# Row maxima of the global attention: reduction, buffering and the sign row of the keys

A Trainium2 kernel in raw Bass, reviewed for correctness before it was run.

## The reference

~~~python
import jax, jax.numpy as jnp
from jax import lax
import numpy as np
D_MODEL = 1024
BATCH = 1
SEQ = 2048
DEPTH = 1
HEAD_DIM = 64
N_HEADS = D_MODEL // HEAD_DIM
N_HEADS_A = N_HEADS // 2
N_KV_A = N_HEADS_A // 4
N_HEADS_B = N_HEADS - N_HEADS_A
N_KV_B = N_HEADS_B // 4
D_FF = 4 * D_MODEL
GRID_W = 64
BLOCK = 128
WINDOW = 128
N_BUCKETS = 32
MAX_DISTANCE = 128
ROPE_THETA = 10000.0
EPS = 1e-6
NEG_INF = -1e30
IN_WIDTHS = (N_HEADS_A * HEAD_DIM, N_KV_A * HEAD_DIM, N_KV_A * HEAD_DIM,
             N_HEADS_B * HEAD_DIM, N_KV_B * HEAD_DIM, N_KV_B * HEAD_DIM)
IN_TOTAL = sum(IN_WIDTHS)
kernel_name = "hybrid_axial_global_window_sink_encoder"
def rmsnorm(x, g):
    xf = x.astype(jnp.float32)
    y = xf * lax.rsqrt(jnp.mean(xf * xf, axis=-1, keepdims=True) + EPS)
    return (y * g.astype(jnp.float32)).astype(x.dtype)
def _rope_half(x, ang):
    cos = jnp.cos(ang).astype(x.dtype)
    sin = jnp.sin(ang).astype(x.dtype)
    x1, x2 = jnp.split(x, 2, axis=-1)
    return jnp.concatenate([x1 * cos - x2 * sin, x2 * cos + x1 * sin], axis=-1)
def axial_rope(x, row, col):
    half = HEAD_DIM // 2
    nf = half // 2
    freqs = ROPE_THETA ** (-jnp.arange(nf, dtype=jnp.float32) / nf)
    ang_r = row.astype(jnp.float32)[:, None] * freqs[None, :]
    ang_c = col.astype(jnp.float32)[:, None] * freqs[None, :]
    return jnp.concatenate([_rope_half(x[..., :half], ang_r),
                            _rope_half(x[..., half:], ang_c)], axis=-1)
def t5_bucket(rel):
    nb = N_BUCKETS // 2
    ret = (rel > 0).astype(jnp.int32) * nb
    n = jnp.abs(rel)
    max_exact = nb // 2
    nf = jnp.maximum(n, 1).astype(jnp.float32)
    large = max_exact + (jnp.log(nf / max_exact) / np.float32(np.log(MAX_DISTANCE / max_exact))
                         * (nb - max_exact)).astype(jnp.int32)
    large = jnp.minimum(large, nb - 1)
    return ret + jnp.where(n < max_exact, n, large)
def global_axial_gqa(q, k, v, gq, gk):
    bsz, s_len = q.shape[0], q.shape[1]
    rows = s_len // GRID_W
    row = jnp.repeat(jnp.arange(rows, dtype=jnp.int32), GRID_W)
    col = jnp.tile(jnp.arange(GRID_W, dtype=jnp.int32), rows)
    q = rmsnorm(q, gq).transpose(0, 2, 1, 3)
    k = rmsnorm(k, gk).transpose(0, 2, 1, 3)
    v = v.transpose(0, 2, 1, 3)
    q = axial_rope(q, row, col)
    k = axial_rope(k, row, col)
    grp = N_HEADS_A // N_KV_A
    nblk = s_len // BLOCK
    qb = jnp.moveaxis(q.reshape(bsz, N_KV_A, grp, nblk, BLOCK, HEAD_DIM), 3, 0)
    scale = HEAD_DIM ** -0.5
    def one_block(qblk):
        s = jnp.einsum('bkgqd,bksd->bkgqs', qblk, k).astype(jnp.float32) * scale
        p = jax.nn.softmax(s, axis=-1).astype(v.dtype)
        return jnp.einsum('bkgqs,bksd->bkgqd', p, v)
    o = lax.map(one_block, qb)
    return o.transpose(1, 0, 4, 2, 3, 5).reshape(bsz, s_len, N_HEADS_A * HEAD_DIM)
def window_sink_gqa(q, k, v, sink, rel_table):
    bsz, s_len = q.shape[0], q.shape[1]
    grp = N_HEADS_B // N_KV_B
    nblk = s_len // BLOCK
    span = 3 * BLOCK
    qb = jnp.moveaxis(q.transpose(0, 2, 1, 3).reshape(bsz, N_KV_B, grp, nblk, BLOCK, HEAD_DIM), 3, 0)
    pad = ((0, 0), (0, 0), (BLOCK, BLOCK), (0, 0))
    kp = jnp.pad(k.transpose(0, 2, 1, 3), pad)
    vp = jnp.pad(v.transpose(0, 2, 1, 3), pad)
    a = jnp.arange(BLOCK, dtype=jnp.int32)
    c = jnp.arange(span, dtype=jnp.int32)
    rel = c[None, :] - BLOCK - a[:, None]
    band = jnp.abs(rel) <= WINDOW
    bias = rel_table[t5_bucket(rel)]
    bias = bias.transpose(2, 0, 1).reshape(N_KV_B, grp, BLOCK, span).astype(jnp.float32)
    sink_l = sink.reshape(N_KV_B, grp, 1).astype(jnp.float32)
    scale = HEAD_DIM ** -0.5
    def one_block(args):
        qblk, n = args
        start = n * BLOCK
        kblk = lax.dynamic_slice_in_dim(kp, start, span, axis=2)
        vblk = lax.dynamic_slice_in_dim(vp, start, span, axis=2)
        kpos = start - BLOCK + c
        valid = band & ((kpos >= 0) & (kpos < s_len))[None, :]
        s = jnp.einsum('bkgqd,bksd->bkgqs', qblk, kblk).astype(jnp.float32) * scale + bias
        s = jnp.where(valid, s, NEG_INF)
        m = jnp.maximum(jnp.max(s, axis=-1), sink_l)
        p = jnp.exp(s - m[..., None])
        denom = jnp.sum(p, axis=-1) + jnp.exp(sink_l - m)
        w = (p / denom[..., None]).astype(vblk.dtype)
        return jnp.einsum('bkgqs,bksd->bkgqd', w, vblk)
    o = lax.map(one_block, (qb, jnp.arange(nblk, dtype=jnp.int32)))
    return o.transpose(1, 0, 4, 2, 3, 5).reshape(bsz, s_len, N_HEADS_B * HEAD_DIM)
def setup_inputs(seed: int = 0) -> dict:
    key = jax.random.key(seed)
    ks = jax.random.split(key, 16)
    f32 = jnp.float32
    def gain(k, shape):
        return 1.0 + 0.02 * jax.random.normal(k, shape, f32)
    return {
        "x": jax.random.normal(ks[0], (BATCH, SEQ, D_MODEL), f32),
        "w_in": jax.random.normal(ks[1], (DEPTH, D_MODEL, IN_TOTAL), f32) * D_MODEL ** -0.5,
        "w_o": jax.random.normal(ks[2], (DEPTH, D_MODEL, D_MODEL), f32) * D_MODEL ** -0.5,
        "g_pre_mix": gain(ks[3], (DEPTH, D_MODEL)),
        "g_post_mix": gain(ks[4], (DEPTH, D_MODEL)),
        "q_norm_a": gain(ks[5], (DEPTH, HEAD_DIM)),
        "k_norm_a": gain(ks[6], (DEPTH, HEAD_DIM)),
        "sink_b": 0.5 * jax.random.normal(ks[7], (DEPTH, N_HEADS_B), f32),
        "rel_bias": 0.5 * jax.random.normal(ks[8], (N_BUCKETS, N_HEADS_B), f32),
        "g_pre_ffn": gain(ks[9], (DEPTH, D_MODEL)),
        "w_ffn_up": jax.random.normal(ks[10], (DEPTH, D_MODEL, D_FF), f32) * D_MODEL ** -0.5,
        "w_ffn_down": jax.random.normal(ks[11], (DEPTH, D_FF, D_MODEL), f32) * D_FF ** -0.5,
        "g_post_ffn": gain(ks[12], (DEPTH, D_MODEL)),
    }
def reference(x, w_in, w_o, g_pre_mix, g_post_mix, q_norm_a, k_norm_a, sink_b, rel_bias,
              g_pre_ffn, w_ffn_up, w_ffn_down, g_post_ffn):
    bsz, s_len, _ = x.shape
    split_idx = [int(i) for i in np.cumsum(IN_WIDTHS)[:-1]]
    for l in range(DEPTH):
        h = rmsnorm(x, g_pre_mix[l])
        proj = h @ w_in[l]
        qa, ka, va, qb, kb, vb = jnp.split(proj, split_idx, axis=-1)
        qa = qa.reshape(bsz, s_len, N_HEADS_A, HEAD_DIM)
        ka = ka.reshape(bsz, s_len, N_KV_A, HEAD_DIM)
        va = va.reshape(bsz, s_len, N_KV_A, HEAD_DIM)
        qb = qb.reshape(bsz, s_len, N_HEADS_B, HEAD_DIM)
        kb = kb.reshape(bsz, s_len, N_KV_B, HEAD_DIM)
        vb = vb.reshape(bsz, s_len, N_KV_B, HEAD_DIM)
        out_a = global_axial_gqa(qa, ka, va, q_norm_a[l], k_norm_a[l])
        out_b = window_sink_gqa(qb, kb, vb, sink_b[l], rel_bias)
        mix = jnp.concatenate([out_a, out_b], axis=-1) @ w_o[l]
        x = x + rmsnorm(mix, g_post_mix[l])
        h = rmsnorm(x, g_pre_ffn[l])
        u = jax.nn.relu(h @ w_ffn_up[l])
        f = (u * u) @ w_ffn_down[l]
        x = x + rmsnorm(f, g_post_ffn[l])
    return x
_drawn_inputs = setup_inputs
def setup_inputs(seed=0):
    import zlib
    import numpy as np
    out = dict(_drawn_inputs(seed))
    spreads = {}
    factors = {'g_post_mix': 10.369,
     'q_norm_a': 8.0,
     'k_norm_a': 8.0,
     'sink_b': 64.0,
     'g_pre_ffn': 37.899,
     'g_post_ffn': 59.894}
    for name, (base, spread) in spreads.items():
        noise = np.random.default_rng([zlib.crc32(name.encode()), seed]).standard_normal(out[name].shape)
        drawn = base * np.exp(spread * noise) if base else spread * noise
        out[name] = __import__('jax').numpy.asarray(drawn.astype(out[name].dtype))
    for name, factor in factors.items():
        out[name] = (out[name] * factor).astype(out[name].dtype)
    return out
~~~

## The kernel before

This version passed the check below.

Parts that the change does not touch are left out, as marked.

~~~python
from contextlib import ExitStack
import numpy as np
import concourse.bass as bass
from concourse import mybir
F32 = mybir.dt.float32
F32R = mybir.dt.float32r
ACT = mybir.ActivationFunctionType
ALU = mybir.AluOpType
AX = mybir.AxisListType.X
P = 128
D = 1024
SEQ = 2048
FF = 4 * D
HD = 64
HEADS = D // HD
NG = 2
GRP = 4
KT = D // P
NT = SEQ // P
IN_TOTAL = 1536
WINDOW = 128
SPAN = 3 * P
N_BUCKETS = 32
MAX_DISTANCE = 128
GRID_W = 64
ROPE_THETA = 10000.0
EPS = 1e-6
NEG_INF = -1e30
SCALE = HD ** -0.5
QB = 512
NB = 512
FC = FF // P
CH = 512
NC = SEQ // CH
# ... lines 35 to 56 left out
def make_alloc(nc, ctx):
    def sb(name, shape, dt=F32):
        return ctx.enter_context(nc.sbuf_tensor(name, shape, dt))
    def ps(name, shape):
        return ctx.enter_context(nc.psum_tensor(name, shape, F32))
    def sem(name):
        return ctx.enter_context(nc.semaphore(name))
# ... lines 64 to 68 left out
def project(nc, a, scratch):
    with ExitStack() as ctx:
# ... lines 71 to 106 left out
        def sem(name):
            scratch["project_sems"].append(ctx.enter_context(nc.semaphore(name)))
# ... lines 109 to 252 left out
        def _(dve):
            def variance(t, s):
                dve.wait_ge(ss_ready, t + 1)
                at_least(dve, rstd_ready, t - 1)
                nc.vector.tensor_scalar(var[:, s:s + 1], ss[:, s:s + 1], 1.0 / D, EPS, ALU.mult, ALU.add).then_inc(var_made, 1)
            def normalise(t, s):
                dve.wait_ge(rstd_ready, t + 1)
                at_least(dve, xt_done, t - 1)
                nc.vector.scalar_tensor_tensor(out=xn[:, s], in0=x_in[:, s], scalar=rstd[:, s:s + 1], in1=g_pre[:],
                                               op0=ALU.mult, op1=ALU.mult).then_inc(xn_made, 1)
            def xt_low(t, s):
                dve.wait_ge(xt_hi_made, t + 1)
# ... lines 265 to 276 left out
            dve.wait_ge(gains_in, 16 * 12)
            nc.vector.tensor_scalar(gain[:, 0:8], gain[:, 0:8], SCALE, None, ALU.mult)
            def split(hi, lo, value):
                nc.vector.tensor_copy(hi.bitcast(F32R), value)
                nc.vector.drain()
                return nc.vector.tensor_tensor(lo, value, hi, ALU.subtract)
            def tile(t, s, p):
# ... lines 284 to 289 left out
                qk = heads_view(proj[:, s, 0:640], 10)
                nc.vector.tensor_tensor(tmp[:], qk, qk, ALU.mult)
                nc.vector.drain()
                nc.vector.tensor_reduce(head_ss[:], tmp[:], AX, ALU.add)
                nc.vector.drain()
                nc.vector.tensor_scalar(head_var[:], head_ss[:], 1.0 / HD, EPS, ALU.mult, ALU.add).then_inc(head_var_made, 1)
                if not known(t, NT - 2):
                    normalise(t + 2, s)
# ... lines 298 to 303 left out
                dve.wait_ge(head_rstd_ready, t + 1)
                nc.vector.tensor_tensor(rot[:], qk, spread(head_rstd[:].unsqueeze(2), [P, 10, HD]), ALU.mult)
                nc.vector.drain()
                nc.vector.tensor_tensor(rot[:], rot[:], gain[:], ALU.mult)
                nc.vector.drain()
                ct = cos[:, bass.ds(t, 1)] if not isinstance(t, int) else cos[:, t:t + 1]
# ... lines 310 to 314 left out
                for j in range(2):
                    nc.vector.tensor_tensor(tv[:, :, :, j], rv[:, :, :, 1 - j],
                                            spread(sp_[:, :, :, j], [P, 10, 2, 16]), ALU.mult)
                nc.vector.drain()
                nc.vector.tensor_tensor(rot[:], rot[:], spread(ct, [P, 10, HD]), ALU.mult)
                nc.vector.drain()
                nc.vector.tensor_tensor(rot[:], rot[:], tmp[:], ALU.add)
# ... lines 322 to 365 left out
                    return
                chunk(t, s, 0)
                if not known(t, NT - 1):
                    turn(t + 1, 1 - s)
                if not (isinstance(t, int) and t < 2):
                    turn_qk(t - 2, s, 1)
                chunk(t, s, 1)
                chunk(t, s, 2)
                turn_qk(t - 1, 1 - s, 0)
            sweep(pe, NT // 2, tile)
            turn_qk(NT - 2, 0, 1)
            for b in (1, 0):
                turn_qk(NT - 1, 1, b)
def local_queries(eng, scratch, tile, rows, n, landed):
    b, g = n // NG, n % NG
    heads = slice(8 + GRP * g, 8 + GRP * (g + 1))
    slot = tile[0:rows.stop - rows.start, n % 4]
    eng.dma_start(slot.bitcast(F32).rearrange("p (h c) -> p h c", h=GRP),
                  scratch["q_t"].rearrange("h p (t c) -> t p h c", c=P)[b][rows, heads]).then_inc(landed, 16)
def attend_global(nc, a, scratch):
    ITER = GRP * (SEQ // QB)
    TOTAL = NG * ITER
    UNITS = NT // 2
    HC = SEQ // QB
    QT = QB // P
    PAIRS = QT * SEQ // (2 * NB)
    LAG = 2
    SLOTS = 4
    QS = 4
    EARLY = 3
    BY_ADDS = UNITS - 1
    ADDS = BY_ADDS
    ONE_LOW, ONE_HIGH = HD, HD + 32
    with ExitStack() as ctx:
        sb, ps, sem = make_alloc(nc, ctx)
        kt = sb("kt", [P, NG, 2, SEQ], F32R)
        v = sb("v", [P, NT, NG, 2 * HD], F32R)
        v_one = sb("v_one", [P, NT, NG, 2 * HD], F32R)
        q_all = sb("q_all", [P, QS, QB], F32R)
        q_max = sb("q_max", [P, QS, QB], F32R)
        p_hi = sb("p_hi", [P, SLOTS, 2 * QB], F32R)
        p_lo = sb("p_lo", [P, SLOTS, 2 * QB], F32R)
        p_sum = sb("p_sum", [P, 2, 2 * QB])
        part_max = sb("part_max", [P, QT, PAIRS // QT])
        row_max = sb("row_max", [P, QT])
        neg_max = sb("neg_max", [P, 2, QT], F32R)
        o_a = sb("o_a", [P, 2, QB])
        o_b = sb("o_b", [P, 2, QB])
        o_down = sb("o_down", [P, 2, QB])
        o_half = sb("o_half", [P, QB])
        o_sum = sb("o_sum", [P, 2, QB])
        ones_high = sb("g_ones_high", [P, 2 * HD])
        ones_low = sb("g_ones_low", [P, 2 * HD], F32R)
        table = sb("table", [N_BUCKETS + 1, 8])
        onehot = sb("onehot", [N_BUCKETS + 1, 512])
        bias_row = sb("bias_row_sb", [8, 512])
        wkt, wq_all, wq_one = scratch["wkt"], scratch["wq_all"], scratch["wq_one"]
        p_all = scratch["up_first"][:].rearrange("p (s k) c -> p s (k c)", s=2)
        s_ps = ps("s_ps", [P, 4, NB])
        m_ps = ps("m_ps", [P, 2, NB])
        oa_ps = ps("oa_ps", [P, NB])
        ob_ps = ps("ob_ps", [P, NB])
        filled = sem("g_filled")
        tables_in = sem("g_tables_in")
        row_product, row_ready, row_spread = sem("g_row_product"), sem("g_row_ready"), sem("g_row_spread")
        local_filled, local_loaded = sem("g_local_filled"), sem("g_local_loaded")
        k_loaded = [[sem(f"g_k_loaded{g}{c}") for c in range(2)] for g in range(NG)]
        k_low_loaded = [sem(f"g_k_low_loaded{g}") for g in range(NG)]
        v_loaded = [sem(f"g_v_loaded{g}") for g in range(NG)]
        v_copied = sem("g_v_copied")
        q_loaded = [sem(f"g_q_loaded{s}") for s in range(QS)]
        max_product, max_reduced = sem("g_max_product"), sem("g_max_reduced")
        max_ready = sem("g_max_ready")
        max_placed = [sem(f"g_max_placed{s}") for s in range(2)]
        scores_ready, p_hi_ready, probs_ready = sem("g_scores_ready"), sem("g_p_hi_ready"), sem("g_probs_ready")
        p_lo_ready, added = sem("g_p_lo_ready"), sem("g_added")
        high_used, low_used, sum_used = sem("g_high_used"), sem("g_low_used"), sem("g_sum_used")
        oa_kept, ob_kept = sem("g_oa_kept"), sem("g_ob_kept")
        shifted = [sem(f"g_shifted{s}") for s in range(2)]
        summed = sem("g_summed")
        den_stored = [sem(f"g_den_stored{s}") for s in range(2)]
        o_stored = [sem(f"g_o_stored{s}") for s in range(2)]
        def pair_of(n, u):
            return n + (2 if u >= UNITS - EARLY else 1), (u + EARLY) % UNITS
        def first_bank(m):
            return (m_ps, s_ps[:, 0:2], s_ps[:, 2:4])[m % 3][:, 0:2]
        q_chunks = scratch["q_t"].rearrange("h p (c q) -> h c p q", q=QB)
        o_chunks = scratch["o_t"].rearrange("h p (c q) -> h c p q", q=QB)
        def load_k_low(eng, g):
            eng.dma_start(kt[0:HD, g, 1].bitcast(F32), scratch["k_t"][g, HD:2 * HD]).then_inc(k_low_loaded[g], 16)
        def load_v(eng, g):
            eng.dma_start(v[:, :, g].bitcast(F32), scratch["v_glob"][:, :, g].rearrange("t p c -> p t c")).then_inc(v_loaded[g], 16)
        block = ctx.enter_context(nc.Block())
        @block.sync
        def _(sp):
            def load_q(n):
                at_least(sp, scores_ready, UNITS * (n - QS + 1))
                sp.dma_start(q_all[:, n % QS].bitcast(F32), q_chunks[n // HC, n % HC]).then_inc(q_loaded[n % QS], 16)
                sp.dma_start(q_max[0:HD, n % QS].bitcast(F32), q_chunks[n // HC, n % HC, HD:2 * HD]).then_inc(q_loaded[n % QS], 16)
            def load_k(g):
                for c in range(2):
                    cols = slice(c * 2 * NB, (c + 1) * 2 * NB)
                    for half in (slice(0, HD), slice(HD, 2 * HD)):
                        sp.dma_start(kt[half, g, 0, cols].bitcast(F32), scratch["k_t"][g, 0:HD, cols]).then_inc(k_loaded[g][c], 16)
            def place_max(n):
                sp.wait_ge(max_ready, n + 1)
                for t in range(QT):
                    row = q_max[HD:HD + 1, n % QS, t * P:(t + 1) * P].bitcast(F32)
                    sp.dma_start(row.unsqueeze(2), neg_max[:, n % 2, t:t + 1].bitcast(F32)).then_inc(max_placed[n % 2], 16)
            def shift(n):
                s = n % 2
                sp.wait_ge(oa_kept, n + 1)
                at_least(sp, summed, n - 1)
                sp.dma_start(o_down[0:HD, s], o_a[HD:2 * HD, s]).then_inc(shifted[s], 16)
                sp.wait_ge(ob_kept, n + 1)
                sp.dma_start(scratch["den"][0, n:n + 1], o_b[ONE_LOW:ONE_LOW + 1, s]).then_inc(den_stored[s], 16)
                if n > 0:
                    sp.dma_start(scratch["den"][1, n - 1:n], o_b[ONE_HIGH:ONE_HIGH + 1, s]).then_inc(den_stored[s], 16)
            def store(n):
                s = n % 2
                sp.wait_ge(summed, n + 1)
                sp.dma_start(o_chunks[n // HC, n % HC], o_sum[0:HD, s]).then_inc(o_stored[s], 16)
            def load_local_keys(c):
                cols = slice(P + c * SEQ // 4, P + (c + 1) * SEQ // 4)
                from_cols = slice(c * SEQ // 4, (c + 1) * SEQ // 4)
                keys = scratch["k_t"].rearrange("g p n -> p g n")[:, NG:, from_cols]
                for half in (slice(0, HD), slice(HD, 2 * HD)):
                    sp.dma_start(wkt[half, :, 0, cols].bitcast(F32), keys[0:HD]).then_inc(local_loaded, 16)
                sp.dma_start(wkt[0:HD, :, 1, cols].bitcast(F32), keys[HD:]).then_inc(local_loaded, 16)
            load_q(0)
            load_k(0)
            load_q(1)
            load_q(2)
            place_max(0)
            for n in range(TOTAL):
                if n % ITER == 1 and n // ITER + 1 < NG:
                    load_k(n // ITER + 1)
                if n == 2:
                    sp.wait_ge(row_ready, 1)
                    sp.dma_start(scratch["bias"], bias_row[:].unsqueeze(1).to_broadcast([8, P, 512])).then_inc(row_spread, 16)
                if n % ITER == 2 and n // ITER + 1 < NG:
                    load_k_low(sp, n // ITER + 1)
                    load_v(sp, n // ITER + 1)
                if TOTAL - 16 <= n < TOTAL - 12:
                    load_local_keys(n - TOTAL + 16)
                if TOTAL - 12 <= n < TOTAL - 8:
                    for tile, rows in ((wq_all, slice(0, 2 * HD)), (wq_one, slice(HD, 2 * HD))):
                        local_queries(sp, scratch, tile, rows, n - TOTAL + 12, local_loaded)
                if n == TOTAL - 8:
                    sp.dma_start(scratch["sink"][:], a["sink_b"].to_broadcast([P, 8])).then_inc(local_loaded, 16)
                if n + 3 < TOTAL:
                    load_q(n + 3)
                if n > 0:
                    shift(n - 1)
                if n + 1 < TOTAL:
                    place_max(n + 1)
                if n > 0:
                    store(n - 1)
            shift(TOTAL - 1)
            store(TOTAL - 1)
            sp.wait_ge(ob_kept, TOTAL + 1)
            sp.dma_start(scratch["den"][1, TOTAL - 1:TOTAL], o_b[ONE_HIGH:ONE_HIGH + 1, TOTAL % 2]).then_inc(den_stored[TOTAL % 2], 16)
            sp.wait_ge(row_spread, 16)
            sp.wait_ge(local_loaded, 16 * (4 * 3 + 4 * 2 + 1))
            sp.wait_ge(local_filled, 2)
            for s in range(2):
                sp.wait_ge(o_stored[s], 16 * (TOTAL // 2))
                sp.wait_ge(den_stored[s], 32 * (TOTAL // 2))
        @block.gpsimd
        def _(pool):
            nc.gpsimd.memset(table[N_BUCKETS:N_BUCKETS + 1], 1.0).then_inc(filled, 1)
            nc.gpsimd.memset(kt[HD:HD + 1, :, 1, :].bitcast(F32), 1.0).then_inc(filled, 1)
            pool.drain()
            nc.gpsimd.memset(v_one[:, :, :, HD:ONE_HIGH].bitcast(F32), 1.0)
            pool.drain()
            nc.gpsimd.memset(v_one[:, :, :, ONE_HIGH:].bitcast(F32), 0.0).then_inc(filled, 1)
            pool.drain()
            nc.gpsimd.memset(ones_high[:, 0:ONE_HIGH], 0.0)
            pool.drain()
            nc.gpsimd.memset(ones_high[:, ONE_HIGH:], 1.0)
            nc.gpsimd.memset(ones_low[:].bitcast(F32), 0.0)
            pool.drain()
            nc.gpsimd.memset(ones_low[:, ONE_LOW:ONE_HIGH].bitcast(F32), 1.0).then_inc(filled, 1)
            pool.drain()
            nc.gpsimd.memset(wkt[HD:HD + 1, :, 1].bitcast(F32), 0.0)
            nc.gpsimd.memset(wq_one[HD:HD + 1].bitcast(F32), 1.0)
            pool.drain()
            for end in (0, SEQ + P):
                nc.gpsimd.memset(wkt[:, :, 0, end:end + P].bitcast(F32), 0.0)
                nc.gpsimd.memset(wkt[0:HD, :, 1, end:end + P].bitcast(F32), 0.0)
                pool.drain()
                nc.gpsimd.memset(wkt[HD:HD + 1, :, 1, end:end + P].bitcast(F32), NEG_INF).then_inc(local_filled, 1)
                pool.drain()
            def combine(n):
                s = n % 2
                pool.wait_ge(shifted[s], 16 * (n // 2 + 1))
                nc.gpsimd.tensor_tensor(o_half[0:HD], o_a[0:HD, s], o_down[0:HD, s], ALU.add)
                pool.wait_ge(ob_kept, n + 1)
                at_least(pool, o_stored[s], 16 * (n // 2))
                pool.drain()
                nc.gpsimd.tensor_tensor(o_sum[0:HD, s], o_half[0:HD], o_b[0:HD, s], ALU.add).then_inc(summed, 1)
            for n in range(TOTAL):
                s = n % 2
                for u in range(1, BY_ADDS):
                    pool.drain()
                    if u == 1:
                        at_least(pool, sum_used, n - 1)
                    pool.wait_ge(p_hi_ready, UNITS * n + u + 1)
                    first = p_hi[:, (UNITS * n) % SLOTS].bitcast(F32) if u == 1 else p_sum[:, s]
                    nc.gpsimd.tensor_tensor(p_sum[:, s], first, p_hi[:, (UNITS * n + u) % SLOTS].bitcast(F32), ALU.add).then_inc(added, 1)
                    if u == 4 and n > 0:
                        combine(n - 1)
                pool.drain()
                nc.gpsimd.tensor_tensor(p_sum[:, s, 0:QB], p_sum[:, s, 0:QB], p_sum[:, s, QB:], ALU.add).then_inc(added, 1)
            combine(TOTAL - 1)
        @block.scalar
        def _(act):
# ... lines 583 to 590 left out
                act.wait_ge(low_used, UNITS * (n + 1))
                at_least(act, summed, n - 1)
                at_least(act, den_stored[s], 32 * (n // 2) - (16 if s == 0 else 0) if n > 1 else 0)
                nc.scalar.activation(o_b[:, s], ob_ps[:], ACT.Copy).then_inc(ob_kept, 1)
            def exponentials(n, u):
                at = UNITS * n + u
                slot = at % SLOTS
                scored = s_ps[:, 2 * (u % 2):2 * (u % 2) + 2].rearrange("p b c -> p (b c)")
                act.wait_ge(scores_ready, at + 1)
                at_least(act, high_used, at - SLOTS + 1)
                before = at - SLOTS
                if at >= SLOTS and before % UNITS < BY_ADDS:
                    act.wait_ge(added, ADDS * (before // UNITS) + max(before % UNITS, 1))
                nc.scalar.activation(p_hi[:, slot], scored, ACT.Exp).then_inc(p_hi_ready, 1)
                at_least(act, p_lo_ready, at - 1)
                nc.scalar.activation(p_all[:, u % 2], scored, ACT.Exp).then_inc(probs_ready, 1)
            def copy_v(g):
                act.wait_ge(v_loaded[g], 16)
                nc.scalar.activation(v_one[:, :, g, 0:HD], v[:, :, g, 0:HD].bitcast(F32), ACT.Copy).then_inc(v_copied, 1)
            act.dma_start(onehot[:], a["bucket_onehot"]).then_inc(tables_in, 16)
            act.dma_start(table[0:N_BUCKETS], a["rel_bias"]).then_inc(tables_in, 16)
            load_k_low(act, 0)
            load_v(act, 0)
            copy_v(0)
            for n in range(TOTAL):
                for u in range(UNITS):
                    if u == 4 and n % ITER == ITER - 2 and n // ITER + 1 < NG:
                        copy_v(n // ITER + 1)
                    exponentials(n, u)
                    if u == LAG - 1 and n > 0:
                        keep_a(n - 1)
                        keep_b(n - 1)
            keep_a(TOTAL - 1)
            keep_b(TOTAL - 1)
            act.wait_ge(sum_used, TOTAL)
            act.wait_ge(den_stored[TOTAL % 2], 32 * (TOTAL // 2) - 16)
            act.wait_ge(summed, TOTAL - 1)
            nc.scalar.activation(o_b[:, TOTAL % 2], ob_ps[:], ACT.Copy).then_inc(ob_kept, 1)
        @block.vector
        def _(dve):
            def reduce(n, m):
                products = first_bank(m) if n == 0 else m_ps[:]
                dve.wait_ge(max_product, PAIRS * n + m + 1)
                nc.vector.tensor_reduce(part_max[:, m // (PAIRS // QT), m % (PAIRS // QT):m % (PAIRS // QT) + 1],
                                        products.rearrange("p b c -> p (b c)"), AX, ALU.max).then_inc(max_reduced, 1)
                if m == PAIRS - 1:
                    nc.vector.drain()
                    nc.vector.tensor_reduce(row_max[:], part_max[:], AX, ALU.max)
                    nc.vector.drain()
                    at_least(dve, max_placed[n % 2], 16 * QT * (n // 2))
                    nc.vector.tensor_scalar(neg_max[:, n % 2], row_max[:], -1.0, None, ALU.mult).then_inc(max_ready, 1)
            def low(n, u):
                at = UNITS * n + u
                slot = at % SLOTS
                dve.wait_ge(probs_ready, at + 1)
                at_least(dve, low_used, at - SLOTS + 1)
                nc.vector.tensor_tensor(p_lo[:, slot], p_all[:, u % 2], p_hi[:, slot].bitcast(F32), ALU.subtract).then_inc(p_lo_ready, 1)
            dve.wait_ge(row_product, 1)
            nc.vector.tensor_copy(bias_row[:], ob_ps[0:8]).then_inc(row_ready, 1)
            for m in range(PAIRS):
                reduce(0, m)
            for m in range(EARLY):
                reduce(1, m)
            for n in range(TOTAL):
                for u in range(UNITS):
                    if n > 0 or u > 0:
                        low(n if u else n - 1, (u - 1) % UNITS)
                    ahead, m = pair_of(n, u)
                    if ahead < TOTAL:
                        reduce(ahead, m)
            low(TOTAL - 1, UNITS - 1)
        @block.tensor
        def _(pe):
            def max_products(n, m):
                bank = first_bank(m) if n == 0 else m_ps
                t, c = m // (PAIRS // QT), 2 * (m % (PAIRS // QT))
                pe.wait_ge(q_loaded[n % QS], 32 * (n // QS + 1))
                pe.wait_ge(k_loaded[n // ITER][m % (PAIRS // QT)], 32)
                if n == 0:
                    at_least(pe, max_reduced, m - 2)
                elif n == 1 and m == 0:
                    pe.wait_ge(max_reduced, PAIRS)
                else:
                    pe.wait_ge(max_reduced, PAIRS * n + m)
                for e in range(2):
                    last = nc.tensor.matmul(bank[:, e], q_all[:, n % QS, t * P:(t + 1) * P],
                                            kt[:, n // ITER, 0, (c + e) * NB:(c + e + 1) * NB], start=True, stop=True)
                last.then_inc(max_product, 1)
            def scores(n, u):
                at = UNITS * n + u
                g = n // ITER
                if u == 0:
                    pe.wait_ge(max_placed[n % 2], 16 * QT * (n // 2 + 1))
                    pe.wait_ge(k_low_loaded[g], 16)
                if n == 0 and u < 2:
                    pe.wait_ge(filled, 2)
                    pe.wait_ge(max_reduced, PAIRS)
                at_least(pe, probs_ready, at - 1)
                for e in range(2):
                    keys = slice((2 * u + e) * P, (2 * u + e + 1) * P)
                    bank = s_ps[:, 2 * (u % 2) + e]
                    nc.tensor.matmul(bank, kt[:, g, 0, keys], q_all[:, n % QS], start=True, stop=False)
                    last = nc.tensor.matmul(bank, kt[0:HD + 1, g, 1, keys], q_max[0:HD + 1, n % QS], start=False, stop=True)
                last.then_inc(scores_ready, 1)
            def weigh(n, u):
# ... lines 696 to 720 left out
            pe.wait_ge(tables_in, 32)
            pe.wait_ge(filled, 1)
            nc.tensor.matmul(ob_ps[0:8], table[:], onehot[:], start=True, stop=True).then_inc(row_product, 1)
            for m in range(PAIRS):
                max_products(0, m)
            for m in range(EARLY):
                max_products(1, m)
            pe.wait_ge(row_ready, 1)
            pe.wait_ge(filled, 4)
            for n in range(TOTAL):
                for u in range(UNITS):
# ... lines 732 to 751 left out
def attend_window(nc, a, scratch):
    TOTAL = NT * NG
    QS = 4
    SB = 3
    with ExitStack() as ctx:
        sb, ps, sem = make_alloc(nc, ctx)
        kt, q_all, q_one, ident, sink = (scratch[name] for name in ("wkt", "wq_all", "wq_one", "ident", "sink"))
        v_in = sb("wv_in", [P, 2, SPAN // P, HD])
        v = sb("wv", [P, 2, SPAN // P, 2 * HD], F32R)
# ... lines 761 to 764 left out
        minus_one = sb("w_minus_one", [P, GRP])
        row_max = sb("w_row_max", [P, 2, GRP])
        neg_max = sb("w_neg_max", [P, 2, GRP])
        sums = sb("w_sums", [P, 2, GRP])
        sink_gap = sb("w_sink_gap", [P, 2, GRP])
# ... lines 770 to 790 left out
        den_loaded, den_inverted, rden_stored = sem("w_den_loaded"), sem("w_den_inverted"), sem("w_rden_stored")
        scores_done, biased, max_ready = sem("w_scores_done"), sem("w_biased"), sem("w_max_ready")
        exps_done, gap_ready, sink_ready, rden_ready = sem("w_exps_done"), sem("w_gap_ready"), sem("w_sink_ready"), sem("w_rden_ready")
        p_turned, pt_hi_made, pt_lo_made = sem("w_p_turned"), sem("w_pt_hi_made"), sem("w_pt_lo_made")
# ... lines 795 to 847 left out
        def _(pool):
# ... lines 849 to 854 left out
            def gap(n, s):
                pool.wait_ge(max_ready, n + 1)
                at_least(pool, sink_ready, n - 1)
                nc.gpsimd.tensor_tensor(sink_gap[:, s], sink[:, GRP * s:GRP * (s + 1)], neg_max[:, s], ALU.add).then_inc(gap_ready, 1)
            def denominator(n, s):
                at_least(pool, rden_ready, n)
# ... lines 861 to 865 left out
            def split_v(n, s, b):
                pool.wait_ge(v_loaded[s], 16 * (b + 1))
                at_least(pool, weighed, n - 1)
                nc.gpsimd.tensor_tensor(v[:, s, :, 0:HD], v_in[:, s], spread(one[:].unsqueeze(2), [P, SPAN // P, HD]), ALU.mult)
                pool.drain()
                nc.gpsimd.tensor_tensor(v[:, s, :, HD:], v_in[:, s], v[:, s, :, 0:HD].bitcast(F32), ALU.subtract).then_inc(v_split, 1)
# ... lines 872 to 876 left out
            for part in range(2):
                for e in range(2):
                    row = 2 * HD * part // 2 + 32 * e
                    last = nc.gpsimd.memset(scratch["pick"][row:row + 1, e * HD:(e + 1) * HD].bitcast(F32), 1.0)
                    if part == 1 and e == 1:
                        last.then_inc(rd_filled, 1)
# ... lines 883 to 895 left out
        def _(act):
            def exponentials(n, s):
                act.wait_ge(max_ready, n + 1)
                at_least(act, rden_ready, n - 1)
                for h in range(GRP):
                    nc.scalar.activation(probs[:, s, h], probs[:, s, h], ACT.Exp, bias=neg_max[:, s, h:h + 1],
                                         accum_out=sums[:, s, h:h + 1]).then_inc(exps_done, 1)
                act.wait_ge(gap_ready, n + 1)
# ... lines 904 to 923 left out
        def _(dve):
            def bias_and_max(n, s):
# ... lines 926 to 928 left out
                for h in range(GRP):
                    head = GRP * s + h
                    dve.wait_ge(scores_done, GRP * n + h + 1)
                    nc.vector.tensor_tensor_reduce(probs[:, s, h], s_ps[:, (GRP * n + h) % SB, 0:SPAN], bias[:, head], 1.0,
                                                   sink[:, head:head + 1], ALU.add, ALU.max, row_max[:, s, h:h + 1]).then_inc(biased, 1)
                dve.drain()
                nc.vector.tensor_scalar(neg_max[:, s], row_max[:, s], -1.0, None, ALU.mult).then_inc(max_ready, 1)
            def low(n, s):
                dve.wait_ge(pt_hi_made, n + 1)
                at_least(dve, weighed, n - 1)
                nc.vector.tensor_tensor(pt_lo[:, s], pt_ps[:], pt_hi[:, s].bitcast(F32), ALU.subtract).then_inc(pt_lo_made, 1)
            def finish(n, s, b):
                dve.wait_ge(o_turned, n + 1)
                dve.wait_ge(rden_ready, n + 1)
                at_least(dve, stored[s], 16 * b)
                nc.vector.tensor_tensor(o[:, s], ta_ps[:, :, 0:HD], spread(rden[:, s].unsqueeze(2), [P, GRP, HD]),
                                        ALU.mult).then_inc(o_ready, 1)
            def invert_denominators():
                dve.wait_ge(den_loaded, 32)
# ... lines 948 to 968 left out
        def _(pe):
            def scores(n, s, b, h):
# ... lines 971 to 974 left out
                qs = slice(h * P, (h + 1) * P)
                nc.tensor.matmul(s_ps[:, (GRP * n + h) % SB, 0:SPAN], q_all[:, n % QS, qs], kt[:, s, 0, keys], start=True, stop=False)
                nc.tensor.matmul(s_ps[:, (GRP * n + h) % SB, 0:SPAN], q_one[0:HD + 1, n % QS, qs], kt[0:HD + 1, s, 1, keys], start=False, stop=True).then_inc(scores_done, 1)
            def turn_probs(n, s, h):
                if h == 0:
# ... lines 980 to 1022 left out
def mix_heads(nc, a, scratch):
    with ExitStack() as ctx:
# ... lines 1025 to 1168 left out
        def _(dve):
            def scale_heads(t, s):
                dve.wait_ge(scaled, t + 1)
                nc.vector.tensor_tensor(sums[:, s], sums[:, s], scale[:], ALU.mult).then_inc(hn_made, 1)
            def heads_low(t, s):
                dve.wait_ge(ht_hi_made, t + 1)
# ... lines 1175 to 1187 left out
            def normalise(t, s):
                dve.wait_ge(x1_squared, t + 1)
                nc.vector.tensor_scalar(var1[:, s:s + 1], ss1[:, s:s + 1], 1.0 / D, EPS, ALU.mult, ALU.add).then_inc(var1_made, 1)
                dve.wait_ge(rstd1_ready, t + 1)
                at_least(dve, xn_turned, t - 1)
                nc.vector.scalar_tensor_tensor(out=xn[:, s], in0=x1[:, s], scalar=rstd1[:, s:s + 1], in1=g_ffn[:],
                                               op0=ALU.mult, op1=ALU.mult).then_inc(xn_made, 1)
            scale_heads(0, 0)
            heads_low(0, 0)
# ... lines 1197 to 1200 left out
            def tile(t, s, p):
# ... lines 1202 to 1210 left out
                dve.drain()
                nc.vector.tensor_scalar(var[:, s:s + 1], ssum[:, s:s + 1], 1.0 / D, EPS, ALU.mult, ALU.add).then_inc(var_made, 1)
                dve.wait_ge(rstd_ready, t + 1)
                at_least(dve, x1_stored[s], 16 * p)
                nc.vector.scalar_tensor_tensor(out=x1[:, s], in0=pj[:, s].rearrange("p c n -> p (c n)"), scalar=rstd[:, s:s + 1],
                                               in1=g_post[:], op0=ALU.mult, op1=ALU.mult).then_inc(y_made, 1)
                dve.drain()
                dve.wait_ge(x_loaded, 16 * (t + 1))
# ... lines 1219 to 1278 left out
def ffn_up(nc, a, scratch):
    PAIRS = FC // 2
    GROUPS = 2
    TOTAL = GROUPS * PAIRS
    HK = KT // 2
    RING = 11
    BANKS = 8
    A11, S2, A12, S3, S1, A22, S4 = range(7)
    C11, C22, C21, C12 = range(4)
    with ExitStack() as ctx:
# ... lines 1289 to 1319 left out
        def _(sp):
            def load_w(n):
                at_least(sp, w_lo_made, 7 * (n - 1))
                sp.dma_start(w_raw[n % 2][:], w_pairs[n % PAIRS]).then_inc(w_loaded[n % 2], 16)
            def load_t(g, o):
                at_least(sp, product_done, 7 * (PAIRS * g - 1) + o + 1)
                sp.dma_start(t_lo[:, o].bitcast(F32), scratch["t"][o]).then_inc(t_loaded[o], 16)
            def store(n):
                for c, (f, q) in ((C11, (0, 0)), (C22, (1, 1)), (C21, (1, 0)), (C12, (0, 1))):
                    sp.wait_ge(act_made, 4 * n + c + 1)
                    sp.dma_start(act_dram[2 * (n // PAIRS) + q, 2 * (n % PAIRS) + f], s_out[:, n % 2, c]).then_inc(s_stored[n % 2], 16)
            load_w(1)
            for n in range(TOTAL):
                if n + 2 < TOTAL:
                    load_w(n + 2)
                if n % PAIRS == PAIRS - 1 and n + 1 < TOTAL:
                    for o in range(4):
                        load_t(n // PAIRS + 1, o)
                if n > 0:
                    store(n - 1)
                if n % PAIRS == PAIRS - 1 and n + 1 < TOTAL:
                    for o in range(4, 7):
                        load_t(n // PAIRS + 1, o)
            store(TOTAL - 1)
            for s in range(2):
                sp.wait_ge(s_stored[s], 64 * (TOTAL // 2))
        @block.scalar
        def _(act):
# ... lines 1348 to 1372 left out
            for n in range(TOTAL):
                turn = n % PAIRS == PAIRS - 1 and n + 1 < TOTAL
                g = n // PAIRS
                w_high(n + 1, 0)
                keep_p1(n)
# ... lines 1378 to 1397 left out
        def _(dve):
# ... lines 1399 to 1423 left out
            for n in range(TOTAL):
                turn = n % PAIRS == PAIRS - 1 and n + 1 < TOTAL
                g = n // PAIRS
                nc.vector.drain()
                w_sums(n + 1)
# ... lines 1429 to 1461 left out
        def _(pe):
            def product(n, o):
                pe.wait_ge(w_lo_made, 7 * n + o + 1)
                if n % PAIRS == 0:
                    pe.wait_ge(t_made, 7 * (n // PAIRS) + o + 1)
                slot = (7 * n + o) % RING
                for k in range(HK):
# ... lines 1469 to 1485 left out
def ffn_down(nc, a, scratch, out):
    GROUPS = 4
    TOTAL = GROUPS * FC
    TT = NB // P
    SLOTS = 6
    RAW = 3
    LAST = 4
    AHEAD = 2
    with ExitStack() as ctx:
# ... lines 1495 to 1584 left out
        def _(dve):
# ... lines 1586 to 1590 left out
            def finish(j, t):
                n = TT * j + t
                dve.wait_ge(squared, n + 1)
                at_least(dve, rstd_ready, n - TT + 1)
                nc.vector.tensor_scalar(var[:, t:t + 1], ss[:, t:t + 1], 1.0 / D, EPS, ALU.mult, ALU.add).then_inc(var_made, 1)
                dve.wait_ge(rstd_ready, n + 1)
                at_least(dve, out_stored[t], 16 * j)
                nc.vector.scalar_tensor_tensor(out=f[:, t], in0=pr[:, t], scalar=rstd[:, t:t + 1], in1=g_post[:],
                                               op0=ALU.mult, op1=ALU.mult).then_inc(scaled, 1)
                nc.vector.drain()
                dve.wait_ge(x1_loaded, 16 * (j + 1))
# ... lines 1602 to 1638 left out
def build(nc, a, out, kind="Internal"):
    def dram(name, shape):
        return nc.dram_tensor(name, shape, F32, kind=kind).ap()
# ... lines 1642 to 1682 left out
def host_constants():
    freqs = np.float32(ROPE_THETA) ** (-np.arange(16, dtype=np.float32) / np.float32(16))
    pos = np.arange(SEQ)
    ang = np.stack([(pos // GRID_W).astype(np.float32)[:, None] * freqs, (pos % GRID_W).astype(np.float32)[:, None] * freqs], 1)
    c, s = np.cos(ang).astype(np.float32), np.sin(ang).astype(np.float32)
    cos = np.stack([c, c], 2).reshape(SEQ, HD)
# ... lines 1689 to 1699 left out
_INS = ["x", "w_in", "w_o", "g_pre_mix", "g_post_mix", "q_norm_a", "k_norm_a", "sink_b", "rel_bias", "g_pre_ffn",
        "w_ffn_up", "w_ffn_down", "g_post_ffn"]
def launch_inputs(nc, inputs):
    arrays, args = {}, {}
    for name, value in {**{n: inputs[n] for n in _INS}, **host_constants()}.items():
        v = np.ascontiguousarray(value)
        arrays[f"in_{name}"] = v
        args[name] = nc.dram_tensor(f"in_{name}", v.shape, mybir.dt.from_np(v.dtype), kind="ExternalInput").ap()
    return arrays, args
def kernel(**inputs):
# ... lines 1710 to 1713 left out
    out = nc.dram_tensor("out", (1, SEQ, D), F32, kind="ExternalOutput").ap()
# ... lines 1715 to 1718 left out
~~~

## The change

The global attention subtracts each query row's maximum by one extra contraction row in the second score matmul. This version stores the maximum with its own sign and puts -1.0 in the matching row of the keys, so the vector engine no longer negates it in a separate instruction. The final reduction writes straight into a double-buffered float32r `row_max` that the placing DMAs read. `part_max` gets two slots, so the next chunk's partial maxima can follow without another drain.

~~~diff
--- before.py
+++ after.py
@@ -405,11 +405,10 @@
         q_max = sb("q_max", [P, QS, QB], F32R)
         p_hi = sb("p_hi", [P, SLOTS, 2 * QB], F32R)
         p_lo = sb("p_lo", [P, SLOTS, 2 * QB], F32R)
         p_sum = sb("p_sum", [P, 2, 2 * QB])
-        part_max = sb("part_max", [P, QT, PAIRS // QT])
-        row_max = sb("row_max", [P, QT])
-        neg_max = sb("neg_max", [P, 2, QT], F32R)
+        part_max = sb("part_max", [P, 2, QT, PAIRS // QT])
+        row_max = sb("row_max", [P, 2, QT], F32R)
         o_a = sb("o_a", [P, 2, QB])
         o_b = sb("o_b", [P, 2, QB])
         o_down = sb("o_down", [P, 2, QB])
         o_half = sb("o_half", [P, QB])
@@ -470,9 +469,9 @@
             def place_max(n):
                 sp.wait_ge(max_ready, n + 1)
                 for t in range(QT):
                     row = q_max[HD:HD + 1, n % QS, t * P:(t + 1) * P].bitcast(F32)
-                    sp.dma_start(row.unsqueeze(2), neg_max[:, n % 2, t:t + 1].bitcast(F32)).then_inc(max_placed[n % 2], 16)
+                    sp.dma_start(row.unsqueeze(2), row_max[:, n % 2, t:t + 1].bitcast(F32)).then_inc(max_placed[n % 2], 16)
             def shift(n):
                 s = n % 2
                 sp.wait_ge(oa_kept, n + 1)
                 at_least(sp, summed, n - 1)
@@ -533,9 +532,9 @@
                 sp.wait_ge(den_stored[s], 32 * (TOTAL // 2))
         @block.gpsimd
         def _(pool):
             nc.gpsimd.memset(table[N_BUCKETS:N_BUCKETS + 1], 1.0).then_inc(filled, 1)
-            nc.gpsimd.memset(kt[HD:HD + 1, :, 1, :].bitcast(F32), 1.0).then_inc(filled, 1)
+            nc.gpsimd.memset(kt[HD:HD + 1, :, 1, :].bitcast(F32), -1.0).then_inc(filled, 1)
             pool.drain()
             nc.gpsimd.memset(v_one[:, :, :, HD:ONE_HIGH].bitcast(F32), 1.0)
             pool.drain()
             nc.gpsimd.memset(v_one[:, :, :, ONE_HIGH:].bitcast(F32), 0.0).then_inc(filled, 1)
@@ -630,16 +629,14 @@
         def _(dve):
             def reduce(n, m):
                 products = first_bank(m) if n == 0 else m_ps[:]
                 dve.wait_ge(max_product, PAIRS * n + m + 1)
-                nc.vector.tensor_reduce(part_max[:, m // (PAIRS // QT), m % (PAIRS // QT):m % (PAIRS // QT) + 1],
+                nc.vector.tensor_reduce(part_max[:, n % 2, m // (PAIRS // QT), m % (PAIRS // QT):m % (PAIRS // QT) + 1],
                                         products.rearrange("p b c -> p (b c)"), AX, ALU.max).then_inc(max_reduced, 1)
                 if m == PAIRS - 1:
                     nc.vector.drain()
-                    nc.vector.tensor_reduce(row_max[:], part_max[:], AX, ALU.max)
-                    nc.vector.drain()
                     at_least(dve, max_placed[n % 2], 16 * QT * (n // 2))
-                    nc.vector.tensor_scalar(neg_max[:, n % 2], row_max[:], -1.0, None, ALU.mult).then_inc(max_ready, 1)
+                    nc.vector.tensor_reduce(row_max[:, n % 2], part_max[:, n % 2], AX, ALU.max).then_inc(max_ready, 1)
             def low(n, u):
                 at = UNITS * n + u
                 slot = at % SLOTS
                 dve.wait_ge(probs_ready, at + 1)
~~~

## The check

The check is the build for the chip, then a run in the instruction-level simulator with its race detector on. The run must end, and the outputs must be finite and agree with the reference within bounds. The ways it can end:

A. it passes
B. a data race: two accesses to the same memory (SBUF, PSUM or DRAM) that nothing orders, a PSUM bank conflict among them
C. a semaphore race: a wait that different increments can meet, or an increment or clear that is not ordered with a wait and can change what the wait sees
D. deadlock or hang: instructions wait on each other for ever, whether the build finds the cycle, the simulator stops, or the run times out
E. NaN or inf turns up in an output or on the way
F. wrong values: finite, but they differ from the reference by more than the check allows
G. a read of memory that was never written or still holds another tile's data, or an access out of bounds
H. the build refuses the kernel: no space, an operand or instruction that the hardware rules do not allow, or a check of the builder such as low-precision accumulation
I. the chip stops the program with an error

## The review, before the run

**Sizes.** `PAIRS` = 4·2048/1024 = 8, `UNITS` = 8, `EARLY` = 3, `QT` = 4, `TOTAL` = 32. `pair_of` gives (n+1, 3..7) and then (n+2, 0..2), so reductions run in strict order of chunk and pair.

**part_max, read after write.** Eight reductions fill `part_max[:, n % 2]`, two columns for each of four query tiles. The first `nc.vector.drain()` stays between the eighth write and the final reduction. Every element is written before it is read.

**part_max, write after read.** The removed drain used to separate the final reduction's read from the next chunk's first write. Now `reduce(n + 1, 0)` writes the other slot. Slot `n % 2` is written again only by chunk n+2, and the drain at pair 7 of chunk n+1 lies between. The same drain orders the two writes of one slot.

**row_max.** The vector engine writes it and SP reads it by DMA. `.then_inc(max_ready, 1)` now sits on the final reduction, the real producer, still one increment per chunk, and `place_max(n)` waits for n+1. For reuse, `at_least(dve, max_placed[n % 2], 16 * QT * (n // 2))` stands before the write. Each chunk adds 64 to its parity's semaphore, so chunk 2 waits for 64 and chunk 4 for 128, exactly the earlier placements. PE's wait on `max_placed` keeps its count.

**Deadlock.** No wait moved to an earlier chunk and no count changed. The final reduction waits for what the negation waited for. `max_reduced` still rises eight times per chunk.

**Sign.** The second score matmul contracts `kt[0:HD + 1, g, 1, keys]` with `q_max[0:HD + 1, n % QS]`. Row `HD` gave 1·(-max) and now gives -1·max. The memset covers both groups and all 2048 columns. `load_k_low` writes only partitions 0 to 63 of level 1, so it never overwrites the row. The maximum products use level 0 alone. `wkt` and `wq_one` have their own rows and are untouched. The `filled` increment stays on the memset, and PE still waits for 2 before the first scores.

**Numerics.** Rounding to float32r then negating equals negating then rounding if rounding is symmetric, and -1.0 is exact. The exponent's argument should be unchanged.

**Shapes and space.** `part_max[:, n % 2]` is [P, 4, 2]. Reducing its last axis gives [P, 4], matching `row_max[:, n % 2]`. Per partition the three old tensors took 32 + 16 + 32 = 80 bytes and the new two take 64 + 32 = 96. The visible tensors stay within the roughly 208 KiB that the Trainium skill's "SBUF — State Buffer" page gives as usable.

**PSUM.** Bank choice and the `max_product` and `max_reduced` handshakes are unchanged. Scores still wait for all eight first reductions before using `s_ps`.

**Least trusted place.** `nc.vector.tensor_reduce(row_max[:, n % 2], part_max[:, n % 2], AX, ALU.max)` now has a float32r output. The other reductions in view write plain float32 (`head_ss`, `part_max`, the old `row_max`). Float32r outputs in view come from copies, elementwise operations and activations. If the builder's low-precision guard accepts only exact float32 for any reduction, it refuses this line. In favour of it: the element is four bytes wide, and a maximum accumulates no rounding error, so a guard meant for sums has no reason to fire. Nothing in the visible code settles this, so it is the one open suspicion.

Chances: A 63%, B 4%, C 1%, D 1%, E 1%, F 4%, G 1%, H 24%, I 1%.

Forecast: A

## The result

The version passed the check. It also gave the right result on a Trainium2 chip.

## An earlier try

An earlier version of this change failed with a data race:

~~~text
RaceCondition: Single-core race (core 0)
WRITE(part_max) without proper synchronization with prior op READ(part_max) which is DVE instruction #371, but this WRITE is only synchronized with DVE instructions through #370.
Prior Instruction I-4802 : DVE TensorReduce out=[dt.float32r@row_max_set:[[8, 128], [1, 4]]] in=[dt.float32@part_max_set:[[8, 128], [2, 4], [1, 2]]] op=AluOpType.max axis=AxisListType.X  update:S[g_max_ready]++1
Current Instruction I-4804 : DVE TensorReduce wait:S[g_max_product]>=9 out=[dt.float32@part_max_set:[[8, 128], [1, 1]]] in=[dt.float32@m_ps_set:[[1024, 128], [1, 1024]]] op=AluOpType.max axis=AxisListType.X  update:S[g_max_reduced]++1
~~~

From that version to this one:

~~~diff
--- before.py
+++ after.py
@@ -400,19 +400,19 @@
         sb, ps, sem = make_alloc(nc, ctx)
         kt = sb("kt", [P, NG, 2, SEQ], F32R)
         v = sb("v", [P, NT, NG, 2 * HD], F32R)
         v_one = sb("v_one", [P, NT, NG, 2 * HD], F32R)
         q_all = sb("q_all", [P, QS, QB], F32R)
         q_max = sb("q_max", [P, QS, QB], F32R)
         p_hi = sb("p_hi", [P, SLOTS, 2 * QB], F32R)
         p_lo = sb("p_lo", [P, SLOTS, 2 * QB], F32R)
         p_sum = sb("p_sum", [P, 2, 2 * QB])
-        part_max = sb("part_max", [P, QT, PAIRS // QT])
+        part_max = sb("part_max", [P, 2, QT, PAIRS // QT])
         row_max = sb("row_max", [P, 2, QT], F32R)
         o_a = sb("o_a", [P, 2, QB])
         o_b = sb("o_b", [P, 2, QB])
         o_down = sb("o_down", [P, 2, QB])
         o_half = sb("o_half", [P, QB])
         o_sum = sb("o_sum", [P, 2, QB])
         ones_high = sb("g_ones_high", [P, 2 * HD])
         ones_low = sb("g_ones_low", [P, 2 * HD], F32R)
         table = sb("table", [N_BUCKETS + 1, 8])
@@ -624,24 +624,24 @@
             act.wait_ge(sum_used, TOTAL)
             act.wait_ge(den_stored[TOTAL % 2], 32 * (TOTAL // 2) - 16)
             act.wait_ge(summed, TOTAL - 1)
             nc.scalar.activation(o_b[:, TOTAL % 2], ob_ps[:], ACT.Copy).then_inc(ob_kept, 1)
         @block.vector
         def _(dve):
             def reduce(n, m):
                 products = first_bank(m) if n == 0 else m_ps[:]
                 dve.wait_ge(max_product, PAIRS * n + m + 1)
-                nc.vector.tensor_reduce(part_max[:, m // (PAIRS // QT), m % (PAIRS // QT):m % (PAIRS // QT) + 1],
+                nc.vector.tensor_reduce(part_max[:, n % 2, m // (PAIRS // QT), m % (PAIRS // QT):m % (PAIRS // QT) + 1],
                                         products.rearrange("p b c -> p (b c)"), AX, ALU.max).then_inc(max_reduced, 1)
                 if m == PAIRS - 1:
                     nc.vector.drain()
                     at_least(dve, max_placed[n % 2], 16 * QT * (n // 2))
-                    nc.vector.tensor_reduce(row_max[:, n % 2], part_max[:], AX, ALU.max).then_inc(max_ready, 1)
+                    nc.vector.tensor_reduce(row_max[:, n % 2], part_max[:, n % 2], AX, ALU.max).then_inc(max_ready, 1)
             def low(n, u):
                 at = UNITS * n + u
                 slot = at % SLOTS
                 dve.wait_ge(probs_ready, at + 1)
                 at_least(dve, low_used, at - SLOTS + 1)
                 nc.vector.tensor_tensor(p_lo[:, slot], p_all[:, u % 2], p_hi[:, slot].bitcast(F32), ALU.subtract).then_inc(p_lo_ready, 1)
             dve.wait_ge(row_product, 1)
             nc.vector.tensor_copy(bias_row[:], ob_ps[0:8]).then_inc(row_ready, 1)
             for m in range(PAIRS):
~~~

## Which parts matter

Each of these was run through the same check:

- the change without its part at lines 537 to 537 (from `nc.gpsimd.memset(kt[HD:HD + 1, :, 1, :].bitcast(F32), 1.0).then_inc(fi`) of the kernel before: produced NaN or inf ("NonfiniteError: dt.float32@s_ps_set:[[2048, 128], [1, 1024]]_acted has 126835 nonfinite elements, 96.76742553710938%")

## Why

**Reuse of `part_max`.** The old code had two drains per chunk. The second stood between the final reduction, which reads `part_max`, and the negation. It therefore also separated that read from the next chunk's first partial maximum. The change removes the negation and this drain.

The earlier try shows what happens when the drain goes and `part_max` keeps one slot. The detector named a write with `wait:S[g_max_product]>=9`. The wait is `PAIRS * n + m + 1` with `PAIRS` = 8, so this is `reduce(1, 0)` in the loop `for m in range(EARLY)`. The read it collided with increments `g_max_ready`. At that point in vector order it can only be chunk 0's final reduction, issued inside `reduce(0, 7)`. Both are vector instructions in program order, and the detector did not count that as ordering.

The passing version writes `part_max[:, n % 2, ...]`, so `reduce(1, 0)` goes to slot 1 while slot 0 may still be being read. Slot 0 is next written by `reduce(2, 0)`. `pair_of(0, u)` gives (1, 3) to (1, 7) for u = 0 to 4 and (2, 0) at u = 5. So `reduce(1, 7)` comes first, and its `nc.vector.drain()` lies between the old read and the new write. The same alternation holds for every later chunk.

**Read of fresh partial maxima.** The remaining drain stands between the eighth partial reduction and the final one. The Trainium skill's "VectorE: DVE Perf Modes" page says the engine's own flush does not make a same-engine read-after-write safe, so an explicit order is needed here, and this drain is the one in the code. Removing it was not run.

**Hand-over of `row_max`.** `.then_inc(max_ready, 1)` is on the final reduction itself, and `place_max(n)` waits for `max_ready` ≥ n+1 before its DMAs. There is still one increment per chunk. Each chunk's placement adds 4·16 = 64 to its parity's semaphore. The line `at_least(dve, max_placed[n % 2], 16 * QT * (n // 2))` asks for exactly the earlier placements of that slot: 64 for chunk 2, 128 for chunk 4.

**The sign.** The maximum is now stored with its own sign, so the extra contraction row must carry the minus. With `kt[HD:HD + 1, :, 1, :]` at -1.0 the product is -1·max, as 1·(-max) was before. The run with the memset left at 1.0 decides this: 126835 elements of one activated score tile, 96.77%, were nonfinite. Adding the maximum instead of subtracting it drives the exponent's argument up until the exponential overflows. `load_k_low` writes partitions 0 to 63 only, so it cannot overwrite the row.

**Rounding.** The maximum is kept in float32r on both sides of the change. A small difference in its rounding would still matter little. The same shift enters every score of a query, and it cancels between the weighted sum and the denominator.

**Float32r reduction output.** The earlier try's message prints a TensorReduce with `out=[dt.float32r@row_max_set...]`. The passing run accepted that form as well.

**Not settled.** No run shows whether the `max_placed` wait is needed. `low` waits on `probs_ready`, which follows scores that already waited for placement, so an indirect order may cover it. Nor does any run separate the gain in time.

## On a chip

The simulator pass alone would leave open how the silicon rounds a float32r maximum and whether one drain suffices between vector instructions that touch `part_max`. The stated result says this version also gave the right result on a Trainium2 chip. That shows the outcome there but does not test each ordering separately.

## The review in hindsight

The review was right. The deciding step was "The removed drain used to separate the final reduction's read from the next chunk's first write", followed by finding the drain of chunk n+1 before slot `n % 2` is used again. The earlier try failed on exactly that pair with one slot, so the reasoning matched the mechanism. The sign paragraph also named the memset as the matching half of the change, which the left-out run confirms.

Two points were weaker. H kept 24% because the float32r output of `tensor_reduce` was left as "the one open suspicion"; the printed code had no second example to close it, and the later tool text did. The numerics paragraph rested on symmetric rounding of the negation, where the cancelling shift in the softmax is the firmer argument.

## What to carry to other kernels

When an instruction and its drain are removed, list every pair of accesses that the drain ordered, including a read before a later overwrite by the same engine. The earlier try shows that the race detector did not take program order as enough between two neighbouring vector instructions. With a second slot, look for the remaining drain, or the wait on the reader's completion, that falls between the last read of a slot and its next write, and count the trips to find it. When a sign moves from one operand to another, change both together: the run with only one half changed gave nonfinite values.
